# A change to a kernel

A Trainium2 kernel in Tile for eight cores. Each change is traced through the code before it is run; then its result is given, and at the end why.

## The inputs

From the reference program:

~~~python
D_MODEL = 1024
BATCH = 1
SEQ = 512
DEPTH = 1
PLE_DIM = 256
HEAD_DIM = 64
BRANCH_WIDTH = D_MODEL // 2
N_BRANCHES = 3
NSA_HEADS = BRANCH_WIDTH // HEAD_DIM
NSA_KV_GROUPS = 2
NSA_HPG = NSA_HEADS // NSA_KV_GROUPS
NSA_KV_WIDTH = NSA_KV_GROUPS * HEAD_DIM
NSA_GATE_WIDTH = 3 * NSA_HEADS
CMP_BLOCK = 32
CMP_STRIDE = 16
CMP_HIDDEN = 2 * HEAD_DIM
SEL_BLOCK = 64
SEL_TOPK = 16
WINDOW = 512
Q_BLOCK = 128
SG_GROUPS = 8
SG_CHUNK = 128
RWKV_HEADS = BRANCH_WIDTH // HEAD_DIM
DECAY_LORA = 64
AAA_LORA = 64
RK_SHIFT_WIDTH = 3 * BRANCH_WIDTH + DECAY_LORA + AAA_LORA
IN_SIZES = (BRANCH_WIDTH, 6 * NSA_KV_WIDTH, NSA_GATE_WIDTH, BRANCH_WIDTH,
            BRANCH_WIDTH, BRANCH_WIDTH, BRANCH_WIDTH,
            RK_SHIFT_WIDTH, BRANCH_WIDTH, N_BRANCHES * D_MODEL)
N_IN = 7 * BRANCH_WIDTH + 6 * NSA_KV_WIDTH + NSA_GATE_WIDTH + RK_SHIFT_WIDTH + N_BRANCHES * D_MODEL
NORM_EPS = 1e-6
LN_EPS = 1e-5
GN_EPS = 64e-5
MASK_NEG = -1e30
FORCE_BONUS = 1e4
~~~

The reference program's inputs, by name, type and shape, before any split over the cores:

~~~text
x: bfloat16 [1, 512, 1024]
p: bfloat16 [1, 1, 512, 256]
norm_g: bfloat16 [1, 1024]
w_in: bfloat16 [1, 1024, 9112]
cmp_w1: bfloat16 [1, 2, 32, 64, 128]
cmp_w2: bfloat16 [1, 2, 128, 64]
cmp_pe: bfloat16 [1, 2, 32, 64]
sg_ln_g: bfloat16 [1, 512]
sg_ln_b: bfloat16 [1, 512]
sg_w: bfloat16 [1, 8, 128, 128]
sg_b: bfloat16 [1, 8, 128]
rk_mu: bfloat16 [1, 1664]
rk_w0: bfloat16 [1, 512]
rk_w2: bfloat16 [1, 64, 512]
rk_a0: bfloat16 [1, 512]
rk_a2: bfloat16 [1, 64, 512]
rk_kk: bfloat16 [1, 8, 64]
rk_ka: bfloat16 [1, 8, 64]
rk_rk: bfloat16 [1, 8, 64]
rk_lnx_g: bfloat16 [1, 512]
rk_lnx_b: bfloat16 [1, 512]
w_branch: bfloat16 [1, 3, 512, 1024]
w_o: bfloat16 [1, 1024, 1024]
ple_norm_g: bfloat16 [1, 1024]
w_ple_gate: bfloat16 [1, 1024, 1024]
w_ple_proj: bfloat16 [1, 256, 1024]
final_norm_g: bfloat16 [1024]
~~~

## The kernel

This version passes the check below. Parts that the changes do not touch are left out, as marked.

~~~python
import concourse.bass as bass
from concourse import mybir
from concourse.replica_groups import get_cc_xor_peer_info
AF = mybir.ActivationFunctionType
ALU = mybir.AluOpType
AX = mybir.AxisListType
BF = mybir.dt.bfloat16
F32 = mybir.dt.float32
I8 = mybir.dt.int8
U8 = mybir.dt.uint8
GROUP = [list(range(8))]
E_OFF = 38.8
HALF_RATE = 0.5 * 0.6065306597126334
def input_shard_spec():
    ax = ("core_a", "core_b", "hbm")
    return {
        "sg_w": (None, ax, None, None),
        "sg_b": (None, ax, None),
        "rk_kk": (None, ax, None),
        "rk_ka": (None, ax, None),
        "rk_rk": (None, ax, None),
        "rk_w0": (None, ax),
# ... lines 23 to 31 left out
def kernel(tc, ins, outs):
    nc = tc.nc
    V, S, T, G = nc.vector, nc.scalar, nc.tensor, nc.gpsimd
    out = outs[0]
    W = ins["w_in"][0].rearrange("(a p) c -> p a c", p=128)
    with tc.sbuf_pool(name="sb", bufs=1) as sb, tc.sbuf_pool(name="rot", bufs=2) as rot, tc.psum_pool(name="ps", bufs=8) as pp:
# ... lines 38 to 41 left out
        def sbt(name, shape, dt=BF):
            if name in share:
                return sb.tile(shape, dt, name=name, tag=share[name])
            return sb.tile(shape, dt, name=name)
        cnt = [0]
        def ps(shape, dt=F32):
            cnt[0] += 1
            return pp.tile(shape, dt, name=f"ps{cnt[0]}", tag="ps")
# ... lines 50 to 56 left out
        ident = sbt("ident", [128, 128])
        G.memset(ident[:], 1.0)
        G.affine_select(ident[:], ident[:], [[1, 128]], ALU.is_equal, 0.0, base=0, channel_multiplier=-1)
        identf = sbt("identf", [128, 128], F32)
# ... lines 61 to 66 left out
        NB = 9
        vinB = sbt("vinB", [NB, 128])
        mu = ins["rk_mu"][0]
        def dup(src):
            return src.unsqueeze(0).broadcast_to([2, 64]).unsqueeze(0)
        def row(r):
            return vinB[r:r + 1, :].rearrange("a (d c) -> a d c", d=2)
# ... lines 74 to 79 left out
        def wload(dst, off, idx=None):
            nc.sync.dma_start(dst, W[:, :, bass.ds(off + (pid if idx is None else idx) * 64, 64)])
# ... lines 82 to 136 left out
        wO = sbt("wO", [128, 8, 1024])
        def pieces(dst, src, n):
            v = src.rearrange("(r p) c -> p r c", p=128)
            return [nc.sync.dma_start(dst[:, r:r + 1, :], v[:, r:r + 1, :]) for r in range(n)]
        def wbload(n):
            return pieces(wB[n], ins["w_branch"][0, n], 4)
        wbload(1)
        late_loads = wbload(2) + pieces(wO, ins["w_o"][0], 8) + wbload(0)
        wG = [sbt(f"wG{h}", [128, 4, 1024]) for h in range(2)]
        for h in range(2):
            late_loads += pieces(wG[h], ins["w_ple_gate"][0, h * 512:(h + 1) * 512], 4)
        def behind(dma, inst):
            info = mybir.DependencyInfo(mybir.DependencyClass.Sync, mybir.DependencyReason.DATA)
            tc.add_manual_dep(dma.ins, inst.ins.name, info, reason="bulk load behind the statistics exchange")
        vinC = sbt("vinC", [8, 128])
        g3 = sbt("g3", [128, 512])
        nc.sync.dma_start(vinC[:], ins["ple_norm_g"][0].rearrange("(a p) -> a p", p=128))
        for h in range(2):
            nc.sync.dma_start(g3[h * 64:(h + 1) * 64, :], ins["final_norm_g"][h * 512:(h + 1) * 512].partition_broadcast(64))
# ... lines 156 to 164 left out
        zeros = sbt("zeros", [128, 512])
# ... lines 166 to 174 left out
        def pool_consts():
            G.memset(LTd[:], 0.0)
            G.memset(Ld[:], 0.0)
            G.memset(masks[:], 1)
            for i in (0, 1):
                q = masks[:, i, :]
                G.affine_select(q, q, [[-16, 8], [0, 16]], ALU.is_ge, 0, base=0, channel_multiplier=1)
                G.affine_select(q, q, [[16, 8], [0, 16]], ALU.is_ge, 0, base=15, channel_multiplier=-1)
            G.affine_select(masks[:, 0], masks[:, 0], [[1, 128]], ALU.is_gt, 0, base=0, channel_multiplier=-1)
            G.affine_select(masks[:, 1], masks[:, 1], [[-1, 128]], ALU.is_gt, 0, base=0, channel_multiplier=1)
            G.memset(twoI[:], 2.0)
            G.affine_select(twoI[:], twoI[:], [[1, 128]], ALU.is_equal, 0.0, base=0, channel_multiplier=-1)
            G.memset(mask_neg[:], 0.0)
            G.affine_select(mask_neg[:], mask_neg[:], [[-1, 128]], ALU.is_ge, -1e30, base=0, channel_multiplier=1)
            G.memset(cmp_neg[:], 0.0)
            G.affine_select(cmp_neg[:], cmp_neg[:], [[128, 4], [-16, 32]], ALU.is_ge, -1e30, base=-31, channel_multiplier=1)
            G.memset(cmp_ok[:], 1.0)
            G.affine_select(cmp_ok[:], cmp_ok[:], [[128, 4], [-16, 32]], ALU.is_ge, 0.0, base=-31, channel_multiplier=1)
        ms = tc.manual_schedule(engines={mybir.EngineType.PE, mybir.EngineType.Activation, mybir.EngineType.DVE, mybir.EngineType.Pool})
        ms.__enter__()
        normg = sbt("normg", [128, 8], F32)
        png = ps([128, 8], BF)
        T.transpose(png[:], vinA[:], ident[0:8, 0:8])
        V.tensor_copy(normg[:], png[:])
        ssum = sbt("ssum", [128, 4], F32)
# ... lines 200 to 203 left out
        def warm_pe(n, width=512):
            pw = ps([128, 512])
            for _ in range(n):
                T.matmul(pw[:, 0:width], zeros[:, 0:128], zeros[:, 0:width], start=True, stop=True)
        warm_pe(8)
        junk = [[rot.tile([128, 512], BF, name=f"junk{i}{e}", tag=f"junk{e}") for e in range(2)] for i in range(4)]
        for i in range(4):
            S.activation(junk[i][0][:], x_sb[:, i, 0:512], AF.Square, accum_out=ssum[:, i:i + 1])
        def combine(g):
            q = slice(2 * g, 2 * g + 2)
            V.scalar_tensor_tensor(ssum[:, q], ssum[:, q], 1.0 / 1024, ssb[:, q], ALU.mult, ALU.add)
            G.tensor_tensor(rstd[:, q], ssum[:, q], nhalf[:, 0:2], ALU.pow)
        def diags(g):
            for i in (2 * g, 2 * g + 1):
                V.tensor_scalar(diag[:, i, :], ident[:], rstd[:, i:i + 1], None, ALU.mult)
# ... lines 219 to 224 left out
        for g in range(2):
            for kk in range(4):
# ... lines 227 to 233 left out
                if kk % 2 == 0:
                    V.tensor_tensor(dst, ph[:], normg[:, 2 * kk:2 * kk + 2].unsqueeze(2).broadcast_to([128, 2, 256]), ALU.mult)
                    if g == 0 and kk == 0:
                        diags(1)
                else:
                    for e in range(2):
                        S.activation(dst[:, e, :], ph[:, e, :], AF.Copy, scale=normg[:, 2 * kk + e:2 * kk + e + 1])
        pool_consts()
        pvb = ps([128, NB + 1], BF)
        T.transpose(pvb[:, 0:NB], vinB[:], ident[0:NB, 0:NB])
        vec = sbt("vec", [128, NB], F32)
        V.tensor_copy(vec[:], pvb[:, 0:NB])
# ... lines 246 to 252 left out
        V.tensor_scalar(gs[64:128, 1:2], vec[64:128, 7:8], -0.5, 1.0, ALU.mult, ALU.add)
        def proj(pj, w, parts, lo=0, hi=8):
            m = min(w.shape[2], 128)
            for a in range(lo, hi):
                for o in range(0, parts, m):
                    T.matmul(pj[o:o + m, :], w[:, a, :], hT[:, a, :], start=a == 0, stop=a == 7, skip_group_check=True)
        def mix_a(name, col, pj, parts):
            tmp = rot.tile([128, 520], BF, name=name + "_t", tag="mixt")
            V.memset(tmp[0:parts, 7:8], 0.0)
            S.activation(tmp[0:parts, 8:520], pj[0:parts, :], AF.Copy, scale=vec[0:parts, col:col + 1])
            return tmp
        def mix_b(name, col, pj, tmp, parts):
            res = sbt(name, [128, 512])
            V.scalar_tensor_tensor(res[0:parts, :], pj[0:parts, :], omu[0:parts, col:col + 1], tmp[0:parts, 7:519], ALU.mult, ALU.add)
            return res
        def mm(dst, lhs, rhs):
            T.matmul(dst, lhs, rhs, start=True, stop=True)
        def rowb(i):
            return rows[:, i, :].unsqueeze(1).broadcast_to([128, 4, 64])
# ... lines 272 to 282 left out
        def send(n):
            with tc.collective(replica_groups=GROUP, shared_outs=[yr[n][:]], sems=1) as cc:
                (recv,) = cc.sems
                inc = cc.remote_dma_broadcast_einops(yr[n][0:64, 1:9, :], ysend[n][0:64], remote_sem=recv, rearrange="R p S f -> S p R f")
                inc += cc.remote_dma_broadcast_einops(yr[n][64:128, 0:8, :], ysend[n][64:128], remote_sem=recv, rearrange="R p S f -> S p R f")
                cc.wait_inc(recv, inc, acquire=[yr[n][:]])
        def turn(n, y):
            p = ps([128, 4, 128], BF)
            for i in range(4):
                for h in range(2):
                    T.transpose(p[h * 64:(h + 1) * 64, i, :], y[:, i, :], ident[:])
            S.copy(ysend[n][:].rearrange("p (a s) f -> p a (s f)", s=2), p[:])
        def bft(name):
            return sbt(name, [128, 8, 64])
        tl = {}
        mgv = mgr[:].rearrange("p r (m f) -> p (r m) f", m=3)
        def tail_x():
            pxo = ps([128, 8, 64], BF)
            for j in range(8):
# ... lines 302 to 307 left out
            T.transpose(ppt[:, 2, 0:8], vinC[:], ident[0:8, 0:8])
            tl["pT"] = sbt("pT", [128, 2, 64])
            V.tensor_copy(tl["pT"][:], ppt[:, 0:2, :])
            tl["vecC"] = sbt("vecC", [128, 8], F32)
            V.tensor_copy(tl["vecC"][:], ppt[:, 2, 0:8])
            ps2 = tl["pairsum"] = sbt("pairsum", [128, 2, 64], F32)
            for h in range(2):
                G.tensor_tensor(ps2[:, h, :], identf[:, 0:64], identf[:, 64:128], ALU.add)
        def tail_ple():
            ppp = ps([128, 512])
            for k in range(2):
                for h in range(2):
                    T.matmul(ppp[h * 64:(h + 1) * 64, :], tl["pT"][:, k, :], wPP[:, k, h * 512:(h + 1) * 512], start=k == 0, stop=k == 1, skip_group_check=True)
            tl["ple"] = sbt("ple", [128, 512])
            S.copy(tl["ple"][:], ppp[:])
        def pX_init():
            tl["pX"] = [ps([128, 4, 64]) for h in range(2)]
            for h in range(2):
                T.matmul(tl["pX"][h][:], twoI[:], tl["xoT"][:, 4 * h:4 * h + 4, :], start=True, stop=False, skip_group_check=True)
        def zmm(n, h):
            if h == 0 or n != 1:
                tl["z", n, h] = ps([128, 8, 64])
            else:
                tl["z", n, 1] = tl["z", n, 0]
            for j in range(4 * h, 4 * h + 4):
                for r in range(4):
                    T.matmul(tl["z", n, h][:, j, :], wB[n][:, r, j * 128:(j + 1) * 128], yr[n][:, 2 * r + 1, :], start=r == 0, stop=r == 3)
        def zgate(n, h):
            if h == 0:
                tl["t", n] = bft(f"t{n}")
            q = slice(4 * h, 4 * h + 4)
            V.scalar_tensor_tensor(tl["t", n][:, q], mgv[:, 8 * n + 4 * h:8 * n + 4 * h + 4, :], 1.0, tl["z", n, h][:, q], ALU.add, ALU.mult)
        def omm(n, h, last=False):
            for j in range(8):
                for k in range(4 * h, 4 * h + 4):
                    T.matmul(tl["pX"][j // 4][:, j % 4, :], wO[:, k, j * 128:(j + 1) * 128], tl["t", n][:, k, :], start=False, stop=last and k == 7, skip_group_check=True)
        def background():
# ... lines 345 to 348 left out
            def tok_evac(i, pt):
                V.bn_stats(stats[:, i, :], pt[:, 64:128])
                S.activation(tht[:, i, :], pt[:, 256:451], AF.Tanh, scale=0.5)
                V.bn_aggr(mv_st[:, i, :], stats[:, i, :])
                S.copy(tv[:, i, :], pt[:, 0:128])
                V.scalar_tensor_tensor(sil[:, i, :], tht[:, i, 0:192], 1.0, pt[:, 256:448], ALU.add, ALU.mult)
                return S.copy(vx[:, i, :, 0:64], pt[:, 128:256].rearrange("p (b f) -> p b f", b=2))
# ... lines 356 to 388 left out
            yield
            proj(pc, wC, 128, 4, 6)
            yield
            proj(pc, wC, 128, 6, 8)
            yield
            sgm_w = sbt("sgm_w", [128, 128])
            G.affine_select(sgm_w[:], sgw[:], [[-1, 128]], ALU.is_ge, 0.0, base=0, channel_multiplier=1)
            pk = ps([128, 512])
            proj(pk, wS, 128, 0, 2)
            yield
            proj(pk, wS, 128, 2, 4)
            yield
            kcv = sbt("kcv", [128, 32, 16])
            S.copy(kcv[:].rearrange("p a b -> p (a b)"), pc[:])
            kpe = sbt("kpe", [128, 2, 32, 16])
            for o in range(2):
                V.tensor_tensor(kpe[:, o], kcv[:], peT[:, o, :].unsqueeze(1).broadcast_to([128, 32, 16]), ALU.add)
            proj(pk, wS, 128, 4, 6)
            yield
# ... lines 408 to 431 left out
            pos = [None, None]
            sc_t, pr_t, prT_t = {}, {}, {}
            def score(b, i):
                lo, hi = b * 64, (b + 1) * 64
                n = (i + 1) * 128
                sc = sc_t[b, i] = ps([128, 512])
                T.matmul(sc[:, 0:n], qT[lo:hi, i * 128:(i + 1) * 128], kT[lo:hi, 0:n], start=True, stop=False, skip_group_check=True)
                T.matmul(sc[:, n - 128:n], ident[:], mask_neg[:], start=False, stop=True, skip_group_check=True)
            def smax(b, i):
                V.reduce_max(mx[:, b, i:i + 1], sc_t[b, i][:, 0:(i + 1) * 128], axis=AX.X)
                V.tensor_scalar(nmx[:, b, i:i + 1], mx[:, b, i:i + 1], -0.125, None, ALU.mult)
            def expo(b, i):
                n = (i + 1) * 128
                pr = pr_t[b, i] = rot.tile([128, 512], BF, name=f"pr{b}{i}", tag="pr")
                S.activation(pr[:, 0:n], sc_t[b, i][:, 0:n], AF.Exp, bias=nmx[:, b, i:i + 1], scale=0.125)
            def trans(b, i):
                ptr = ps([128, 4, 128], BF)
                for k in range(i + 1):
                    T.transpose(ptr[:, k, :], pr_t[b, i][:, k * 128:(k + 1) * 128], ident[:])
                prT = prT_t[b, i] = rot.tile([128, 4, 128], BF, name=f"prT{b}{i}", tag="prT")
                if (b + i) % 2 == 0 or (b, i) == (1, 0):
                    S.copy(prT[:, 0:i + 1, :], ptr[:, 0:i + 1, :])
                else:
                    V.tensor_copy(prT[:, 0:i + 1, :], ptr[:, 0:i + 1, :])
            def av(b, i):
                if pos[b] is None or (b, i) == (1, 0):
                    pos[b] = ps([128, 4, 66])
                for k in range(i + 1):
                    T.matmul(pos[b][:, i, 0:65], prT_t[b, i][:, k, :], vx[:, k, b, 0:65], start=k == 0, stop=k == i)
            mg = sbt("mg", [128, 8, 3, 64])
            pms = {}
            def mg_mm(m, h):
                if h == 0:
                    pms[m] = ps([128, 512])
                for a in range(4 * h, 4 * h + 4):
                    T.matmul(pms[m][:], wM[:, a, m * 128:(m + 1) * 128], hT[:, a, :], start=a == 0, stop=a == 7)
            def mg_ev(m):
                S.activation(mg[:, :, m, :], pms[m][:].rearrange("p (s f) -> p s f", s=8), AF.Tanh, scale=0.5)
# ... lines 470 to 474 left out
            def sg_stats():
                sums = sbt("sums", [128, 4, 2], F32)
                V.tensor_reduce(sums[:].rearrange("p a b -> p (a b)"), st_all[:].rearrange("p r f -> p f r"), axis=AX.X, op=ALU.add)
                var = sbt("var", [128, 4], F32)
                V.tensor_scalar(mean[:], sums[:, :, 0], 0.125, None, ALU.mult)
                mm2 = sbt("mm2", [128, 4], F32)
                V.tensor_tensor(mm2[:], mean[:], mean[:], ALU.mult)
                V.scalar_tensor_tensor(var[:], sums[:, :, 1], 0.125, mm2[:], ALU.mult, ALU.subtract)
                V.tensor_scalar(var[:], var[:], 0.0, 1e-5, ALU.max, ALU.add)
                G.tensor_tensor(srs[:], var[:], nhalf[:, 0:4], ALU.pow)
            def sg_norm():
                for i in range(4):
                    V.tensor_scalar(vn[:, i, :], tv[:, i, 64:128], mean[:, i:i + 1], srs[:, i:i + 1], ALU.subtract, ALU.mult)
                V.tensor_tensor(vn[:], vn[:], rowb(0), ALU.mult)
                V.tensor_tensor(vn[:], vn[:], rowb(1), ALU.add)
            hids = []
            def cmp_a():
                for v in range(2):
                    hth = sbt(f"hth{v}", [128, 31], F32)
                    S.activation(hth[:], phs[v][:, 0:31], AF.Tanh, scale=0.5)
                    hh = sbt(f"hh{v}", [128, 31], F32)
                    V.scalar_tensor_tensor(hh[:], hth[:], 1.0, phs[v][:, 0:31], ALU.add, ALU.mult)
                    hid = sbt(f"hid{v}", [128, 31])
                    V.tensor_scalar(hid[:], hh[:], 0.5, None, ALU.mult)
                    hids.append(hid)
            kv = {}
            def cmp_b():
                pkc = ps([64, 128])
                mm(pkc[:, 0:31], w2c[:, 0, :], hids[0][:])
                mm(pkc[0:31, 64:128], hids[1][:], w2c[:, 1, :])
                kcmp = kv["k"] = sbt("kcmp", [64, 31])
                V.tensor_copy(kcmp[:], pkc[:, 0:31])
                vcmp = kv["v"] = sbt("vcmp", [31, 64])
                V.tensor_copy(vcmp[:], pkc[0:31, 64:128])
            rsum = sbt("rsum", [128, 3, 4], F32)
            def cmp_c():
                psc = ps([128, 4, 32])
                for i in range(4):
                    mm(psc[:, i, 0:31], qT[0:64, i * 128:(i + 1) * 128], kv["k"][:])
                scm = sbt("scm", [128, 4, 31], F32)
                V.tensor_tensor(scm[:], psc[:, :, 0:31], cmp_neg[:, :, 0:31], ALU.add)
                cmx = sbt("cmx", [128, 4], F32)
                V.reduce_max(cmx[:], scm[:], axis=AX.X)
                V.tensor_tensor(scm[:], scm[:], cmx[:].unsqueeze(2).broadcast_to([128, 4, 31]), ALU.subtract)
                pcx = kv["p"] = sbt("pcx", [128, 4, 31], F32)
                S.activation(pcx[:], scm[:], AF.Exp, scale=0.125)
            def cmp_d():
                V.reduce_sum(rsum[:, 0, :], kv["p"][:], axis=AX.X)
                pcb = kv["pb"] = sbt("pcb", [128, 4, 31])
                G.tensor_tensor(pcb[:], kv["p"][:], cmp_ok[:, :, 0:31], ALU.mult)
            def cmp_e():
                pct = ps([31, 4, 128], BF)
                for i in range(4):
                    T.transpose(pct[:, i, :], kv["pb"][:, i, :], ident[:])
                pcT = kv["pT"] = sbt("pcT", [31, 4, 128])
                S.copy(pcT[:], pct[:])
            def cmp_f():
                poc = kv["o"] = ps([128, 4, 64])
                for i in range(4):
                    mm(poc[:, i, :], kv["pT"][:, i, :], kv["v"][:])
            def sg_out():
                pmx = kv["mx"] = ps([128, 4, 64])
                mm(pmx[:], sgwT[:], vn[:])
            def sg_out2():
                V.scalar_tensor_tensor(y1[:], kv["mx"][:], sgb[:], usg[:], ALU.add, ALU.mult)
# ... lines 540 to 542 left out
            def rb(b):
                return rinv[:, b, :].unsqueeze(2).broadcast_to([128, 4, 64])
            def cmp_g():
                V.reciprocal(rinv[:, 0, :], rsum[:, 0, :])
                V.reciprocal(rinv[:, 1, :], pos[0][:, :, 64])
                V.tensor_tensor(rinv[:, 0:2, :], rinv[:, 0:2, :], gates[:, :, 0:2].rearrange("p a b -> p b a"), ALU.mult)
                V.tensor_tensor(oc[:], kv["o"][:], rb(0), ALU.mult)
            def sel_out():
                V.tensor_tensor(o0[:, 0], pos[0][:, :, 0:64], rb(1), ALU.mult)
                V.tensor_tensor(oc[:], oc[:], o0[:, 0], ALU.add)
                V.tensor_tensor(o0[:, 0], oc[:], sil[:, :, 0:64], ALU.mult)
            def win_out(lo, hi):
                q = slice(lo, hi)
                V.reciprocal(rinv[:, 2, q], pos[1][:, q, 64])
                for i in range(lo, hi):
                    V.scalar_tensor_tensor(o0[:, 1, i], pos[1][:, i, 0:64], rinv[:, 2, i:i + 1], gsil[:, i, :], ALU.mult, ALU.mult)
                V.tensor_tensor(y0[:, q], o0[:, 0, q], o0[:, 1, q], ALU.add)
            def turn0(lo, hi):
                if lo > 0:
                    kv["t"] = ps([128, 4, 128], BF)
                p = kv["t"]
                for i in range(lo, hi):
                    for h in range(2):
                        T.transpose(p[h * 64:(h + 1) * 64, i, :], y0[:, i, :], ident[:])
                o = ysend[0][:].rearrange("p (a s) f -> p a (s f)", s=2)
                V.tensor_copy(o[:, lo:hi], p[:, lo:hi])
            order = [(b, 3 - i) for b in range(2) for i in range(4)]
            def send_mg():
                mg_ev(2)
                with tc.collective(replica_groups=GROUP, shared_outs=[mgr[:]], sems=1) as cc:
                    (recv,) = cc.sems
                    inc = cc.remote_dma_broadcast_einops(mgr[:], mg[:].rearrange("p s m f -> p s (m f)"), remote_sem=recv, rearrange="R p S f -> S p R f")
                    cc.wait_inc(recv, inc, acquire=[mgr[:]])
            def MG(m, h):
                return lambda: mg_mm(m, h)
            extra = {0: [MG(0, 0), cmp_a, sg_stats], 1: [MG(0, 1), cmp_b, sg_norm], 2: [MG(1, 0), lambda: mg_ev(0), sg_out, cmp_c],
                     3: [MG(1, 1), sg_out2, cmp_d], 4: [MG(2, 0), lambda: mg_ev(1), lambda: turn(1, y1), lambda: send(1), cmp_e], 5: [MG(2, 1), send_mg, cmp_f],
                     6: [tail_x], 7: [tail_ple, cmp_g, sel_out], 8: [lambda: zmm(1, 0)],
                     9: [lambda: zmm(1, 1), lambda: win_out(1, 4)],
                     10: [lambda: zmm(2, 0), lambda: turn0(1, 4), lambda: win_out(0, 1), lambda: zgate(1, 0), lambda: zmm(2, 1), lambda: turn0(0, 1)]}
            for t in range(11):
                if t == 1:
                    smax(*order[0])
# ... lines 586 to 590 left out
                    expo(*order[t - 1])
                if 0 <= t - 2 < 8:
                    trans(*order[t - 2])
                for f in extra[t][:t < 9]:
                    f()
                if 0 <= t - 3 < 8:
                    av(*order[t - 3])
                for f in extra[t][t < 9:]:
                    f()
                yield
            send(0)
# ... lines 602 to 611 left out
        def bg(n=1):
            for _ in range(n):
                next(bgen, None)
# ... lines 615 to 632 left out
        pjV = ps([128, 512])
# ... lines 634 to 641 left out
        eT = sbt("eT", [64, 4], F32)
        def scan(c):
            V.tensor_tensor_scan(cs[:, c, :], onesf[:], thw[:, c * 128:(c + 1) * 128], 0.0, ALU.add, ALU.add)
        def exps(g):
            q = slice(2 * g, 2 * g + 2)
            S.activation(e3[:, q], cs[:, q], AF.Exp, bias=cst[:, 1:2], scale=HALF_RATE)
            S.activation(e2[:, q, 2:130], cs[:, q], AF.Exp, bias=cst[:, 0:1], scale=-HALF_RATE)
# ... lines 649 to 652 left out
        exps(0)
        n2 = sbt("n2", [128, 4], F32)
        V.tensor_scalar(n2[:], pn[:], 1e-24, None, ALU.max)
        V.reciprocal(n2[:], n2[:])
        pjR = ps([128, 512])
        proj(pjR, wR, 128, 0, 4)
        pnb = ps([64, 512])
        for c in range(4):
            mm(pnb[:, c * 128:(c + 1) * 128], n2[:, c:c + 1].broadcast_to([128, 64]), identf[:])
        proj(pjR, wR, 128, 4, 8)
        scan(2)
        scan(3)
# ... lines 665 to 667 left out
        KN = sbt("KN", [128, 512])
# ... lines 669 to 672 left out
        BK = sbt("BK", [128, 4, 128])
        AR = sbt("AR", [128, 4, 2, 128])
# ... lines 675 to 683 left out
        def gt(name, w=128):
            return [sbt(f"{name}{g}", [128, 2, w]) for g in range(2)]
        RHS, Loff, LakT, A1T, A2T, A3T, TT = (gt(n) for n in ("RHS", "Loff", "LakT", "A1T", "A2T", "A3T", "TT"))
        L8, X0, X1, X2, WU, N4T = (gt(n) for n in ("L8", "X0", "X1", "X2", "WU", "N4T"))
# ... lines 688 to 690 left out
        BKT = sbt("BKT", [128, 4, 128])
        VT = sbt("VT", [128, 4, 64])
# ... lines 693 to 696 left out
        GR = range(2)
# ... lines 698 to 710 left out
        def s1(g):
            p = ps([128, 2, 2, 128])
            for c in range(2):
                cc = 2 * g + c
                mm(p[:, 0, c, :], LTd[:, cc, :], Ld[:, cc, :])
                mm(p[:, 1, c, :], Ld[:, cc, :], LTd[:, cc, :])
            S.copy(L2[g][:], p[:])
        def s2(g):
            p = ps([128, 2, 2, 128])
            for c in range(2):
                mm(p[:, 0, c, :], L2[g][:, 1, c, :], L2[g][:, 0, c, :])
                mm(p[:, 1, c, :], L2[g][:, 0, c, :], L2[g][:, 1, c, :])
            S.copy(L4[g][:], p[:])
            p = ps([128, 2, 128])
            for c in range(2):
                mm(p[:, c, :], L2[g][:, 0, c, :], A1T[g][:, c, :])
            V.tensor_tensor(A2T[g][:], p[:], A1T[g][:], ALU.add)
        def s3(g):
            p = ps([128, 2, 2, 128])
            for c in range(2):
                mm(p[:, 0, c, :], L4[g][:, 1, c, :], L4[g][:, 0, c, :])
                mm(p[:, 1, c, :], L4[g][:, 0, c, :], A2T[g][:, c, :])
            S.copy(L8[g][:], p[:, 0])
            V.tensor_tensor(A3T[g][:], p[:, 1], A2T[g][:], ALU.add)
        def s4(g):
            p = ps([128, 2, 128])
            for c in range(2):
                mm(p[:, c, :], L8[g][:, c, :], A3T[g][:, c, :])
            V.tensor_tensor(TT[g][:], p[:], A3T[g][:], ALU.add)
        def s5(g):
            p = ps([128, 2, 2, 128])
            for c in range(2):
                mm(p[:, 0, c, :], TT[g][:, c, :], Loff[g][:, c, :])
                mm(p[:, 1, c, :], Loff[g][:, c, :], TT[g][:, c, :])
            N1[g] = sbt(f"N1{g}", [128, 2, 2, 128])
            S.copy(N1[g][:], p[:])
            p = ps([128, 2, 128])
            for c in range(2):
                mm(p[:, c, :], TT[g][:, c, :], RHS[g][:, c, :])
            V.tensor_copy(X0[g][:], p[:])
        def s6(g):
            p = ps([128, 2, 2, 128])
            for c in range(2):
                mm(p[:, 0, c, :], N1[g][:, 1, c, :], N1[g][:, 0, c, :])
                mm(p[:, 1, c, :], N1[g][:, 0, c, :], N1[g][:, 1, c, :])
            N2[g] = sbt(f"N2{g}", [128, 2, 2, 128])
            S.copy(N2[g][:], p[:])
            p = ps([128, 2, 128])
            for c in range(2):
                mm(p[:, c, :], N1[g][:, 1, c, :], X0[g][:, c, :])
            V.tensor_tensor(X1[g][:], p[:], X0[g][:], ALU.add)
        def s7(g):
            p = ps([128, 2, 2, 128])
            for c in range(2):
                mm(p[:, 0, c, :], N2[g][:, 0, c, :], N2[g][:, 1, c, :])
                mm(p[:, 1, c, :], N2[g][:, 1, c, :], X1[g][:, c, :])
            S.copy(N4T[g][:], p[:, 0])
            V.tensor_tensor(X2[g][:], p[:, 1], X1[g][:], ALU.add)
        def s8(g):
            p = ps([128, 2, 128])
            for c in range(2):
                mm(p[:, c, :], N4T[g][:, c, :], X2[g][:, c, :])
            V.tensor_tensor(WU[g][:], p[:], X2[g][:], ALU.add)
        rkk = sbt("rkk", [128, 512])
        yadd = sbt("yadd", [128, 4, 64])
        ymul = sbt("ymul", [128, 4, 64])
        bon = sbt("bon", [128, 4], F32)
        def bonus_0():
            G.tensor_scalar(rkk[64:128, :], Fm[64:128, :], vec[64:128, 8:9], None, ALU.mult)
            G.tensor_tensor(rkk[64:128, :], rkk[64:128, :], mR[64:128, :], ALU.mult)
        def bonus_a():
            pbo = ps([128, 4])
            for c in range(4):
                mm(pbo[:, c:c + 1], rkk[64:128, c * 128:(c + 1) * 128], ones[64:128, 0:1])
            V.tensor_copy(bon[:], pbo[:])
        def bonus_b():
            G.tensor_tensor(ymul[:], hsil[:], rowb(2), ALU.mult)
            G.tensor_tensor(yadd[:], VT[:], bon[:].unsqueeze(2).broadcast_to([128, 4, 64]), ALU.mult)
            G.tensor_tensor(yadd[:], yadd[:], rowb(3), ALU.add)
            G.tensor_tensor(yadd[:], yadd[:], hsil[:], ALU.mult)
        bg(3)
        for g in GR:
            front(g)
        bg(3)
        for g in GR:
            s1(g)
        mV = mix_b("mV", 3, pjV, tmpV, 64)
        qT = sbt("qT", [128, 512])
        S.copy(qT[64:128, :], pjV[64:128, :])
        S.copy(qT[0:64, :], pjV[64:128, :])
        pbt = ps([128, 4, 128], BF)
        for c in range(4):
            T.transpose(pbt[:, c, :], BK[:, c, :], ident[:])
        bg(3)
        for g in GR:
            s2(g)
        mR = mix_b("mR", 2, pjR, tmpR, 128)
# ... lines 808 to 822 left out
        V.tensor_copy(VT[:], pav[:, 1])
        for g in GR:
            V.tensor_copy(RHS[g][:, :, 0:64], pav[:, 0, 2 * g:2 * g + 2, :])
        V.tensor_tensor(AR[:, :, 1, :], mR[:].rearrange("p (c t) -> p c t", c=4), e2[:, :, 2:130], ALU.mult)
        bg(3)
        for g in GR:
            s4(g)
        for g in GR:
            plv = ps([128, 2, 64])
            for c in range(2):
                mm(plv[:, c, :], LakT[g][:, c, :], VT[:, 2 * g + c, :])
            S.copy(RHS[g][:, :, 64:128], plv[:])
        bg(3)
        for g in GR:
            s5(g)
        MrbT, MrkT, Mraw = gt("MrbT"), gt("MrkT"), [sbt(f"Mraw{g}", [128, 2, 2, 128]) for g in range(2)]
# ... lines 839 to 853 left out
        bg(3)
        for g in GR:
            s8(g)
        bg(3)
        pC = ps([64, 4, 64])
        T.matmul(pC[:], zeros[:, 0:64], zeros[:, 0:256], start=True, stop=False, skip_group_check=True)
        pY = ps([128, 4, 64])
        T.matmul(pY[:], zeros[:, 0:128], zeros[:, 0:256], start=True, stop=False, skip_group_check=True)
        for c in range(4):
            T.matmul(pY[:, c, :], MrkT[c // 2][:, c % 2, :], VT[:, c, :], start=False, stop=False, skip_group_check=True)
        for c in range(3):
            T.matmul(pC[:, c, :], BKT[:, c, 64:128], VT[:, c, :], start=False, stop=False, skip_group_check=True)
        GT = sbt("GT", [64, 4, 64], F32)
        RwT = [sbt(f"RwT{g}", [64, 2, 128]) for g in GR]
        idf64 = identf[0:64, 0:64].unsqueeze(1)
        for g in GR:
            n = 2 - g
            pGR = ps([64, 512])
            pG = pGR[:, 0:128].rearrange("p (a b) -> p a b", a=2)
            pRw = pGR[:, 256:512].rearrange("p (a b) -> p a b", a=2)
            for c in range(n):
                mm(pG[:, c, :], WU[g][:, c, 0:64], BKT[:, 2 * g + c, 0:64])
            for c in range(n):
                T.matmul(pC[:, 2 * g + c, :], BKT[:, 2 * g + c, 0:64], WU[g][:, c, 64:128], start=False, stop=g == 0 and c == 0, skip_group_check=True)
            for c in range(2):
                mm(pRw[:, c, :], WU[g][:, c, 0:64], MrbT[g][:, c, :])
            V.tensor_tensor(GT[:, 2 * g:2 * g + n, :], pG[:, 0:n, :], idf64.broadcast_to([64, n, 64]), ALU.add)
            V.tensor_tensor(RwT[g][:], pRw, AR[0:64, 2 * g:2 * g + 2, 1, :], ALU.add)
            for c in range(2):
                T.matmul(pY[:, 2 * g + c, :], MrbT[g][:, c, :], WU[g][:, c, 64:128], start=False, stop=g == 0 and c == 0, skip_group_check=True)
        Stf = sbt("Stf", [64, 4, 64], F32)
        Stb = sbt("Stb", [64, 4, 64])
        yst = sbt("yst", [128, 4, 6], F32)
        ymv = sbt("ymv", [128, 4, 2], F32)
        yve = sbt("yve", [128, 4], F32)
        yrs = sbt("yrs", [128, 4], F32)
        yn = sbt("yn", [128, 4, 64], F32)
        y2 = sbt("y2", [128, 4, 64])
        def state(c):
            if c > 0:
                T.matmul(pC[:, c, :], GT[:, c, :], Stf[:, c, :], start=False, stop=True, skip_group_check=True)
            S.activation(Stf[:, c + 1, :], pC[:, c, :], AF.Copy, scale=eT[:, c:c + 1])
            S.activation(Stb[:, c + 1, :], pC[:, c, :], AF.Copy, scale=eT[:, c:c + 1])
        def out_mm(c):
            T.matmul(pY[:, c, :], RwT[c // 2][:, c % 2, :], Stb[:, c, :], start=False, stop=True, skip_group_check=True)
        def norm_a():
            for c in range(4):
                V.bn_stats(yst[:, c, :], pY[:, c, :])
            for c in range(4):
                V.bn_aggr(ymv[:, c, :], yst[:, c, :])
            V.tensor_scalar(yve[:], ymv[:, :, 1], 64e-5, None, ALU.add)
            G.tensor_tensor(yrs[:], yve[:], nhalf[:, 0:4], ALU.pow)
            V.tensor_tensor(yn[:], pY[:], ymv[:, :, 0:1].broadcast_to([128, 4, 64]), ALU.subtract)
        def norm_b():
            V.tensor_tensor(yn[:], yn[:], yrs[:].unsqueeze(2).broadcast_to([128, 4, 64]), ALU.mult)
            G.tensor_tensor(yn[:], yn[:], ymul[:], ALU.mult)
            G.tensor_tensor(y2[:], yn[:], yadd[:], ALU.add)
        state(0)
        bg(1)
        state(1)
# ... lines 914 to 926 left out
        HJ = [slice(4 * h, 4 * h + 4) for h in range(2)]
        def vb(lo):
            return tl["vecC"][:, lo:lo + 4].unsqueeze(2).broadcast_to([128, 4, 64])
        ple, pX = tl["ple"], tl["pX"]
# ... lines 931 to 933 left out
        omm(0, 0)
        omm(0, 1, last=True)
        x1g, sq1, x1b = bft("x1g"), bft("sq1"), bft("x1b")
        for h in range(2):
            V.tensor_tensor(x1g[:, HJ[h]], pX[h][:], vb(4 * h), ALU.mult)
            S.activation(sq1[:, HJ[h]], pX[h][:], AF.Square)
        pg = ps([128, 512])
        ps1 = ps([128, 2])
        def gmm(k):
            for h in range(2):
                T.matmul(pg[h * 64:(h + 1) * 64, :], x1g[:, k, :], wG[k // 4][:, k % 4, h * 512:(h + 1) * 512], start=k == 0, stop=k == 7, skip_group_check=True)
        for k in range(4):
            gmm(k)
        for j in range(8):
            for h in range(2):
                T.matmul(ps1[h * 64:(h + 1) * 64, 0:1], sq1[:, j, :], ones[:, 0:1], start=j == 0, stop=j == 7, skip_group_check=True)
        v1 = sbt("v1", [128, 1], F32)
        V.tensor_scalar(v1[:], ps1[:, 0:1], 4.0 / 1024, 16e-6, ALU.mult, ALU.add)
        r1 = sbt("r1", [128, 1], F32)
        G.tensor_tensor(r1[:], v1[:], nhalf[:, 0:1], ALU.pow)
        S.copy(x1b[:, HJ[0]], pX[0][:])
        V.tensor_copy(x1b[:, HJ[1]], pX[1][:])
        for k in range(4, 8):
            gmm(k)
        pxT = ps([128, 512], BF)
        for j in range(8):
            h = j // 4
            T.transpose(pxT[h * 64:(h + 1) * 64, (j % 4) * 128:(j % 4 + 1) * 128], x1b[:, j, :], ident[:])
        tg, ug, X2, Xp, X2g, fin = (sbt(n, [128, 512]) for n in ("tg", "ug", "X2t", "Xp", "X2g", "fin"))
        ssx = sbt("ssx", [128, 2], F32)
        HC = [slice(256 * h, 256 * h + 256) for h in range(2)]
        for h in range(2):
            S.activation(tg[:, HC[h]], pg[:, HC[h]], AF.Tanh, scale=r1[:])
            V.tensor_tensor(Xp[:, HC[h]], pxT[:, HC[h]], ple[:, HC[h]], ALU.add)
        for h in range(2):
            V.tensor_tensor(ug[:, HC[h]], tg[:, HC[h]], ple[:, HC[h]], ALU.mult)
        for h in range(2):
            V.tensor_tensor(X2[:, HC[h]], Xp[:, HC[h]], ug[:, HC[h]], ALU.add)
            sqo = sq1[:].rearrange("p a b -> p (a b)")[:, HC[h]]
            if h == 0:
                S.activation(sqo, X2[:, HC[h]], AF.Square, accum_out=ssx[:, h:h + 1])
            else:
                V.tensor_tensor_reduce(sqo, X2[:, HC[h]], X2[:, HC[h]], 1.0, 0.0, ALU.mult, ALU.add, ssx[:, h:h + 1])
        ps2 = ps([128, 2])
        for h in range(2):
            T.matmul(ps2[:, 0:1], tl["pairsum"][:].rearrange("p a b -> p (a b)"), ssx[:, h:h + 1], start=h == 0, stop=h == 1)
        v2 = sbt("v2", [128, 1], F32)
        V.tensor_tensor(X2g[:], X2[:], g3[:], ALU.mult)
        V.tensor_scalar(v2[:], ps2[:, 0:1], 1.0 / 1024, 4e-6, ALU.mult, ALU.add)
        r2 = sbt("r2", [128, 1], F32)
        G.tensor_tensor(r2[:], v2[:], nhalf[:, 0:1], ALU.pow)
        V.tensor_scalar(fin[:], X2g[:], r2[:], None, ALU.mult)
        ms.__exit__(None, None, None)
# ... lines 987 to 1000 left out
~~~

## The check

Each version is built for the chip and then run in the instruction-level simulator with its race detector on. The run must end, and the outputs must be finite and agree with the reference within bounds. A version can fail by a data race, a semaphore race, a deadlock, NaN or inf, wrong values, a read of memory that it has not written, or a refusal by the build. The simulator fills memory that was never written with NaN and refuses most reads of bytes that still belong to an earlier tile. Tile gives a tile its slot at its first write; tiles of one tag take their slots in the order in which the code first writes them, while other ready work may be reordered; a deadlock over slots is found when the kernel is built.

## Change 1, to the kernel above

~~~diff
--- before.py
+++ after.py
@@ -143,8 +143,8 @@
         wbload(1)
         late_loads = wbload(2) + pieces(wO, ins["w_o"][0], 8) + wbload(0)
         wG = [sbt(f"wG{h}", [128, 4, 1024]) for h in range(2)]
-        for h in range(2):
-            late_loads += pieces(wG[h], ins["w_ple_gate"][0, h * 512:(h + 1) * 512], 4)
+        late_loads += pieces(wG[0], ins["w_ple_gate"][0, 0:512], 4)
+        last_loads = pieces(wG[1], ins["w_ple_gate"][0, 512:1024], 4)
         def behind(dma, inst):
             info = mybir.DependencyInfo(mybir.DependencyClass.Sync, mybir.DependencyReason.DATA)
             tc.add_manual_dep(dma.ins, inst.ins.name, info, reason="bulk load behind the statistics exchange")
@@ -190,6 +190,17 @@
             G.affine_select(cmp_neg[:], cmp_neg[:], [[128, 4], [-16, 32]], ALU.is_ge, -1e30, base=-31, channel_multiplier=1)
             G.memset(cmp_ok[:], 1.0)
             G.affine_select(cmp_ok[:], cmp_ok[:], [[128, 4], [-16, 32]], ALU.is_ge, 0.0, base=-31, channel_multiplier=1)
+        qz = sbt("qz", [128, 2, 512])
+        kcmp = sbt("kcmp", [128, 31])
+        RwT = [sbt(f"RwT{g}", [128, 2, 128]) for g in range(2)]
+        Stb = sbt("Stb", [128, 4, 64])
+        def pool_zeros():
+            G.memset(qz[64:128, 0, :], 0.0)
+            G.memset(qz[0:64, 1, :], 0.0)
+            G.memset(kcmp[64:128, :], 0.0)
+            for g in range(2):
+                G.memset(RwT[g][64:128], 0.0)
+            G.memset(Stb[64:128], 0.0)
         ms = tc.manual_schedule(engines={mybir.EngineType.PE, mybir.EngineType.Activation, mybir.EngineType.DVE, mybir.EngineType.Pool})
         ms.__enter__()
         normg = sbt("normg", [128, 8], F32)
@@ -239,6 +250,7 @@
                     for e in range(2):
                         S.activation(dst[:, e, :], ph[:, e, :], AF.Copy, scale=normg[:, 2 * kk + e:2 * kk + e + 1])
         pool_consts()
+        pool_zeros()
         pvb = ps([128, NB + 1], BF)
         T.transpose(pvb[:, 0:NB], vinB[:], ident[0:NB, 0:NB])
         vec = sbt("vec", [128, NB], F32)
@@ -313,6 +325,7 @@
             ps2 = tl["pairsum"] = sbt("pairsum", [128, 2, 64], F32)
             for h in range(2):
                 G.tensor_tensor(ps2[:, h, :], identf[:, 0:64], identf[:, 64:128], ALU.add)
+            G.tensor_scalar(ps2[:], ps2[:], 1.0 / 1024, None, ALU.mult)
         def tail_ple():
             ppp = ps([128, 512])
             for k in range(2):
@@ -391,6 +404,8 @@
             yield
             proj(pc, wC, 128, 6, 8)
             yield
+            kcv = sbt("kcv", [128, 32, 16])
+            S.copy(kcv[:].rearrange("p a b -> p (a b)"), pc[:])
             sgm_w = sbt("sgm_w", [128, 128])
             G.affine_select(sgm_w[:], sgw[:], [[-1, 128]], ALU.is_ge, 0.0, base=0, channel_multiplier=1)
             pk = ps([128, 512])
@@ -398,8 +413,6 @@
             yield
             proj(pk, wS, 128, 2, 4)
             yield
-            kcv = sbt("kcv", [128, 32, 16])
-            S.copy(kcv[:].rearrange("p a b -> p (a b)"), pc[:])
             kpe = sbt("kpe", [128, 2, 32, 16])
             for o in range(2):
                 V.tensor_tensor(kpe[:, o], kcv[:], peT[:, o, :].unsqueeze(1).broadcast_to([128, 32, 16]), ALU.add)
@@ -432,10 +445,9 @@
             pos = [None, None]
             sc_t, pr_t, prT_t = {}, {}, {}
             def score(b, i):
-                lo, hi = b * 64, (b + 1) * 64
                 n = (i + 1) * 128
                 sc = sc_t[b, i] = ps([128, 512])
-                T.matmul(sc[:, 0:n], qT[lo:hi, i * 128:(i + 1) * 128], kT[lo:hi, 0:n], start=True, stop=False, skip_group_check=True)
+                T.matmul(sc[:, 0:n], qz[:, b, i * 128:(i + 1) * 128], kT[:, 0:n], start=True, stop=False, skip_group_check=True)
                 T.matmul(sc[:, n - 128:n], ident[:], mask_neg[:], start=False, stop=True, skip_group_check=True)
             def smax(b, i):
                 V.reduce_max(mx[:, b, i:i + 1], sc_t[b, i][:, 0:(i + 1) * 128], axis=AX.X)
@@ -452,7 +464,10 @@
                 if (b + i) % 2 == 0 or (b, i) == (1, 0):
                     S.copy(prT[:, 0:i + 1, :], ptr[:, 0:i + 1, :])
                 else:
-                    V.tensor_copy(prT[:, 0:i + 1, :], ptr[:, 0:i + 1, :])
+                    ev = V.tensor_copy(prT[:, 0:i + 1, :], ptr[:, 0:i + 1, :])
+                    if (b, i) == (1, 2):
+                        for d in last_loads:
+                            behind(d, ev)
             def av(b, i):
                 if pos[b] is None or (b, i) == (1, 0):
                     pos[b] = ps([128, 4, 66])
@@ -502,15 +517,14 @@
                 pkc = ps([64, 128])
                 mm(pkc[:, 0:31], w2c[:, 0, :], hids[0][:])
                 mm(pkc[0:31, 64:128], hids[1][:], w2c[:, 1, :])
-                kcmp = kv["k"] = sbt("kcmp", [64, 31])
-                V.tensor_copy(kcmp[:], pkc[:, 0:31])
+                V.tensor_copy(kcmp[0:64, :], pkc[:, 0:31])
                 vcmp = kv["v"] = sbt("vcmp", [31, 64])
                 V.tensor_copy(vcmp[:], pkc[0:31, 64:128])
             rsum = sbt("rsum", [128, 3, 4], F32)
             def cmp_c():
                 psc = ps([128, 4, 32])
                 for i in range(4):
-                    mm(psc[:, i, 0:31], qT[0:64, i * 128:(i + 1) * 128], kv["k"][:])
+                    mm(psc[:, i, 0:31], qz[:, 0, i * 128:(i + 1) * 128], kcmp[:])
                 scm = sbt("scm", [128, 4, 31], F32)
                 V.tensor_tensor(scm[:], psc[:, :, 0:31], cmp_neg[:, :, 0:31], ALU.add)
                 cmx = sbt("cmx", [128, 4], F32)
@@ -577,9 +591,9 @@
                 return lambda: mg_mm(m, h)
             extra = {0: [MG(0, 0), cmp_a, sg_stats], 1: [MG(0, 1), cmp_b, sg_norm], 2: [MG(1, 0), lambda: mg_ev(0), sg_out, cmp_c],
                      3: [MG(1, 1), sg_out2, cmp_d], 4: [MG(2, 0), lambda: mg_ev(1), lambda: turn(1, y1), lambda: send(1), cmp_e], 5: [MG(2, 1), send_mg, cmp_f],
-                     6: [tail_x], 7: [tail_ple, cmp_g, sel_out], 8: [lambda: zmm(1, 0)],
+                     6: [tail_x], 7: [tail_ple], 8: [lambda: zmm(1, 0)],
                      9: [lambda: zmm(1, 1), lambda: win_out(1, 4)],
-                     10: [lambda: zmm(2, 0), lambda: turn0(1, 4), lambda: win_out(0, 1), lambda: zgate(1, 0), lambda: zmm(2, 1), lambda: turn0(0, 1)]}
+                     10: [lambda: zmm(2, 0), lambda: turn0(1, 4), lambda: zgate(1, 0), lambda: win_out(0, 1), lambda: zmm(2, 1), lambda: turn0(0, 1)]}
             for t in range(11):
                 if t == 1:
                     smax(*order[0])
@@ -591,10 +605,13 @@
                     expo(*order[t - 1])
                 if 0 <= t - 2 < 8:
                     trans(*order[t - 2])
-                for f in extra[t][:t < 9]:
-                    f()
+                if t < 9:
+                    extra[t][0]()
                 if 0 <= t - 3 < 8:
                     av(*order[t - 3])
+                if t == 6:
+                    cmp_g()
+                    sel_out()
                 for f in extra[t][t < 9:]:
                     f()
                 yield
@@ -653,12 +670,13 @@
         exps(0)
         n2 = sbt("n2", [128, 4], F32)
         V.tensor_scalar(n2[:], pn[:], 1e-24, None, ALU.max)
-        V.reciprocal(n2[:], n2[:])
+        n2b = sbt("n2b", [128, 4])
+        V.reciprocal(n2b[:], n2[:])
         pjR = ps([128, 512])
         proj(pjR, wR, 128, 0, 4)
         pnb = ps([64, 512])
         for c in range(4):
-            mm(pnb[:, c * 128:(c + 1) * 128], n2[:, c:c + 1].broadcast_to([128, 64]), identf[:])
+            mm(pnb[:, c * 128:(c + 1) * 128], n2b[:, c:c + 1].broadcast_to([128, 64]), ident[:])
         proj(pjR, wR, 128, 4, 8)
         scan(2)
         scan(3)
@@ -795,9 +813,6 @@
         for g in GR:
             s1(g)
         mV = mix_b("mV", 3, pjV, tmpV, 64)
-        qT = sbt("qT", [128, 512])
-        S.copy(qT[64:128, :], pjV[64:128, :])
-        S.copy(qT[0:64, :], pjV[64:128, :])
         pbt = ps([128, 4, 128], BF)
         for c in range(4):
             T.transpose(pbt[:, c, :], BK[:, c, :], ident[:])
@@ -827,6 +842,8 @@
         bg(3)
         for g in GR:
             s4(g)
+        for h in range(2):
+            S.copy(qz[h * 64:(h + 1) * 64, h, :], pjV[64:128, :])
         for g in GR:
             plv = ps([128, 2, 64])
             for c in range(2):
@@ -856,15 +873,12 @@
             s8(g)
         bg(3)
         pC = ps([64, 4, 64])
-        T.matmul(pC[:], zeros[:, 0:64], zeros[:, 0:256], start=True, stop=False, skip_group_check=True)
         pY = ps([128, 4, 64])
-        T.matmul(pY[:], zeros[:, 0:128], zeros[:, 0:256], start=True, stop=False, skip_group_check=True)
         for c in range(4):
-            T.matmul(pY[:, c, :], MrkT[c // 2][:, c % 2, :], VT[:, c, :], start=False, stop=False, skip_group_check=True)
+            T.matmul(pY[:, c, :], MrkT[c // 2][:, c % 2, :], VT[:, c, :], start=c == 0, stop=False, skip_group_check=True)
         for c in range(3):
-            T.matmul(pC[:, c, :], BKT[:, c, 64:128], VT[:, c, :], start=False, stop=False, skip_group_check=True)
+            T.matmul(pC[:, c, :], BKT[:, c, 64:128], VT[:, c, :], start=c == 0, stop=False, skip_group_check=True)
         GT = sbt("GT", [64, 4, 64], F32)
-        RwT = [sbt(f"RwT{g}", [64, 2, 128]) for g in GR]
         idf64 = identf[0:64, 0:64].unsqueeze(1)
         for g in GR:
             n = 2 - g
@@ -878,22 +892,23 @@
             for c in range(2):
                 mm(pRw[:, c, :], WU[g][:, c, 0:64], MrbT[g][:, c, :])
             V.tensor_tensor(GT[:, 2 * g:2 * g + n, :], pG[:, 0:n, :], idf64.broadcast_to([64, n, 64]), ALU.add)
-            V.tensor_tensor(RwT[g][:], pRw, AR[0:64, 2 * g:2 * g + 2, 1, :], ALU.add)
+            V.tensor_tensor(RwT[g][0:64], pRw, AR[0:64, 2 * g:2 * g + 2, 1, :], ALU.add)
+        for g in GR:
             for c in range(2):
                 T.matmul(pY[:, 2 * g + c, :], MrbT[g][:, c, :], WU[g][:, c, 64:128], start=False, stop=g == 0 and c == 0, skip_group_check=True)
         Stf = sbt("Stf", [64, 4, 64], F32)
-        Stb = sbt("Stb", [64, 4, 64])
         yst = sbt("yst", [128, 4, 6], F32)
         ymv = sbt("ymv", [128, 4, 2], F32)
         yve = sbt("yve", [128, 4], F32)
         yrs = sbt("yrs", [128, 4], F32)
         yn = sbt("yn", [128, 4, 64], F32)
         y2 = sbt("y2", [128, 4, 64])
+        ynb = sbt("ynb", [128, 4, 64])
         def state(c):
             if c > 0:
                 T.matmul(pC[:, c, :], GT[:, c, :], Stf[:, c, :], start=False, stop=True, skip_group_check=True)
             S.activation(Stf[:, c + 1, :], pC[:, c, :], AF.Copy, scale=eT[:, c:c + 1])
-            S.activation(Stb[:, c + 1, :], pC[:, c, :], AF.Copy, scale=eT[:, c:c + 1])
+            S.activation(Stb[0:64, c + 1, :], pC[:, c, :], AF.Copy, scale=eT[:, c:c + 1])
         def out_mm(c):
             T.matmul(pY[:, c, :], RwT[c // 2][:, c % 2, :], Stb[:, c, :], start=False, stop=True, skip_group_check=True)
         def norm_a():
@@ -905,9 +920,9 @@
             G.tensor_tensor(yrs[:], yve[:], nhalf[:, 0:4], ALU.pow)
             V.tensor_tensor(yn[:], pY[:], ymv[:, :, 0:1].broadcast_to([128, 4, 64]), ALU.subtract)
         def norm_b():
-            V.tensor_tensor(yn[:], yn[:], yrs[:].unsqueeze(2).broadcast_to([128, 4, 64]), ALU.mult)
-            G.tensor_tensor(yn[:], yn[:], ymul[:], ALU.mult)
-            G.tensor_tensor(y2[:], yn[:], yadd[:], ALU.add)
+            V.tensor_tensor(ynb[:], yn[:], yrs[:].unsqueeze(2).broadcast_to([128, 4, 64]), ALU.mult)
+            V.tensor_tensor(ynb[:], ynb[:], ymul[:], ALU.mult)
+            V.tensor_tensor(y2[:], ynb[:], yadd[:], ALU.add)
         state(0)
         bg(1)
         state(1)
@@ -937,13 +952,15 @@
         for h in range(2):
             V.tensor_tensor(x1g[:, HJ[h]], pX[h][:], vb(4 * h), ALU.mult)
             S.activation(sq1[:, HJ[h]], pX[h][:], AF.Square)
-        pg = ps([128, 512])
+        pg = [ps([128, 256]) for n in range(2)]
         ps1 = ps([128, 2])
-        def gmm(k):
-            for h in range(2):
-                T.matmul(pg[h * 64:(h + 1) * 64, :], x1g[:, k, :], wG[k // 4][:, k % 4, h * 512:(h + 1) * 512], start=k == 0, stop=k == 7, skip_group_check=True)
-        for k in range(4):
-            gmm(k)
+        def gmm(n, lo, hi):
+            for k in range(lo, hi):
+                for h in range(2):
+                    T.matmul(pg[n][h * 64:(h + 1) * 64, :], x1g[:, k, :], wG[k // 4][:, k % 4, h * 512 + n * 256:h * 512 + n * 256 + 256], start=k == 0, stop=k == 7, skip_group_check=True)
+        gmm(0, 0, 4)
+        V.tensor_copy(x1b[:, HJ[1]], pX[1][:])
+        S.copy(x1b[:, HJ[0]], pX[0][:])
         for j in range(8):
             for h in range(2):
                 T.matmul(ps1[h * 64:(h + 1) * 64, 0:1], sq1[:, j, :], ones[:, 0:1], start=j == 0, stop=j == 7, skip_group_check=True)
@@ -951,35 +968,30 @@
         V.tensor_scalar(v1[:], ps1[:, 0:1], 4.0 / 1024, 16e-6, ALU.mult, ALU.add)
         r1 = sbt("r1", [128, 1], F32)
         G.tensor_tensor(r1[:], v1[:], nhalf[:, 0:1], ALU.pow)
-        S.copy(x1b[:, HJ[0]], pX[0][:])
-        V.tensor_copy(x1b[:, HJ[1]], pX[1][:])
-        for k in range(4, 8):
-            gmm(k)
+        gmm(0, 4, 8)
         pxT = ps([128, 512], BF)
         for j in range(8):
             h = j // 4
             T.transpose(pxT[h * 64:(h + 1) * 64, (j % 4) * 128:(j % 4 + 1) * 128], x1b[:, j, :], ident[:])
+        gmm(1, 0, 8)
         tg, ug, X2, Xp, X2g, fin = (sbt(n, [128, 512]) for n in ("tg", "ug", "X2t", "Xp", "X2g", "fin"))
         ssx = sbt("ssx", [128, 2], F32)
         HC = [slice(256 * h, 256 * h + 256) for h in range(2)]
         for h in range(2):
-            S.activation(tg[:, HC[h]], pg[:, HC[h]], AF.Tanh, scale=r1[:])
+            S.activation(tg[:, HC[h]], pg[h][:], AF.Tanh, scale=r1[:])
             V.tensor_tensor(Xp[:, HC[h]], pxT[:, HC[h]], ple[:, HC[h]], ALU.add)
         for h in range(2):
             V.tensor_tensor(ug[:, HC[h]], tg[:, HC[h]], ple[:, HC[h]], ALU.mult)
-        for h in range(2):
             V.tensor_tensor(X2[:, HC[h]], Xp[:, HC[h]], ug[:, HC[h]], ALU.add)
             sqo = sq1[:].rearrange("p a b -> p (a b)")[:, HC[h]]
-            if h == 0:
-                S.activation(sqo, X2[:, HC[h]], AF.Square, accum_out=ssx[:, h:h + 1])
-            else:
-                V.tensor_tensor_reduce(sqo, X2[:, HC[h]], X2[:, HC[h]], 1.0, 0.0, ALU.mult, ALU.add, ssx[:, h:h + 1])
+            S.activation(sqo, X2[:, HC[h]], AF.Square, accum_out=ssx[:, h:h + 1])
         ps2 = ps([128, 2])
-        for h in range(2):
-            T.matmul(ps2[:, 0:1], tl["pairsum"][:].rearrange("p a b -> p (a b)"), ssx[:, h:h + 1], start=h == 0, stop=h == 1)
+        T.matmul(ps2[:], tl["pairsum"][:].rearrange("p a b -> p (a b)"), ssx[:], start=True, stop=True)
         v2 = sbt("v2", [128, 1], F32)
         V.tensor_tensor(X2g[:], X2[:], g3[:], ALU.mult)
-        V.tensor_scalar(v2[:], ps2[:, 0:1], 1.0 / 1024, 4e-6, ALU.mult, ALU.add)
+        ss2 = sbt("ss2", [128, 2], F32)
+        V.tensor_copy(ss2[:, 0:1], ps2[:, 0:1])
+        V.scalar_tensor_tensor(v2[:], ps2[:, 1:2], 4e-6, ss2[:, 0:1], ALU.add, ALU.add)
         r2 = sbt("r2", [128, 1], F32)
         G.tensor_tensor(r2[:], v2[:], nhalf[:, 0:1], ALU.pow)
         V.tensor_scalar(fin[:], X2g[:], r2[:], None, ALU.mult)
~~~

### Trace

1. Hunks in diff order:
 - Loads: `wG[1]` pieces leave `late_loads` for `last_loads`.
 - Hoisted tiles: `qz` [128,2,512], `kcmp` [128,31], `RwT`, `Stb` at 128 partitions, with `pool_zeros`.
 - `pairsum` scaled by 1/1024.
 - `kcv` copied earlier from `pc`.
 - `score` and `cmp_c` contract over 128 partitions through `qz`.
 - `last_loads` go behind the copy in `trans(1,2)`.
 - `cmp_g`, `sel_out` move from t=7 to t=6; `zgate(1,0)` and `win_out(0,1)` swap.
 - `n2b` bf16; the `qT` copies become `qz` copies after `s4`.
 - Zero matmuls on `pC` and `pY` go; the `pY` loop splits.
 - `norm_b` writes `ynb` on DVE.
 - Tail: `pg` in two banks, `x1b` copies earlier, both squares on ACT, one `ps2` matmul, `ss2`.

2. Can `last_loads` hang? `(b + i) % 2` for (1,2) is 1, and it is not (1,0), so the else branch binds `ev` and four pieces are tied to it, at t=7. `tail_x` at t=6 needs `vinC`, whose sync load is written after the `wG[1]` pieces. A strict code order on SP would close a cycle. But `manual_schedule` names PE, Activation, DVE and Pool only, so SP work is ordered by readiness: a load that depends on `ev` is not ready until `ev` is placed, while `vinC` and `g3` need nothing. `ev` itself does not need `wG[1]`, whose first reader is `gmm(0, 4, 8)` in the tail. No cycle follows.

3. Who writes `qz` before `score`? Pool zeroes `qz[64:128, 0]` and `qz[0:64, 1]`; the copies with h=0 and h=1 fill `qz[0:64, 0]` and `qz[64:128, 1]` from `pjV[64:128, :]`. The four parts cover the tile. For b=0 the upper half contributes 0 × `kT[64:128]`, finite since the old b=1 scores read those rows. `cmp_c` multiplies zeroed `qz[64:128, 0]` by zeroed `kcmp[64:128]`; `kcmp[0:64]` comes from `cmp_b` at t=1, one trip before `cmp_c` at t=2.

4. Is the copy after `s4` early enough in code order? At t=10 `zmm(2, 0)` reads `yr[2]`, which depends on `y2` from `norm_b`, defined after `bg(3)` before `pC`. So t=10 lies after the state chain has begun. Counting back, the `bg(3)` before `pC` and the one before `s8` hold six steps of `background`, and the `bg(3)` before `s5` plus left-out calls hold earlier ones. If the left-out part has two `bg(3)` and the state chain holds t=9 and t=10, trip 0 lands around `s7`. The exact count is partly left out; the printed lines put no `score` ahead of `s4`.

5. Does `pjV` hold its PSUM slot too long? It stays live across s2 to s4. `pjR` is also live until `mR` after `s2`. Within a stage, the s-tiles are released by copies in the same stage. `pc` is released one or two trips earlier by the moved `kcv`. Nothing printed shows eight tiles held at once; `score` tiles do not exist yet. The remaining long-lived background tiles are partly left out.

6. Loop by hand. t=0: `extra[0][0]`, then the rest, as before. t=3: `MG(1,1)`, `av(0,3)`, then the rest. t=6: `tail_x`, `av(0,0)`, the last of `pos[0]`, then `cmp_g` reads `pos[0][:, :, 64]` and `kv["o"]` from t=5. `pos[0]` is complete. t=10: slice `[False:]` runs everything after `av(1,0)`. `zgate(1,0)` now precedes `win_out(0,1)` on DVE; it waits for `mgr` (sent at t=5) and `z[1,0]`, all from earlier sends, not from `send(0)`. `turn0(0,1)` still follows `win_out(0,1)`.

7. Do `pC` and `pY` keep their sums without zeroing? The Trainium skill's PSUM page says that a matmul starting a group clears the bits over the whole bank on the written quadrants, and later ones overwrite where clear. `pY` c=0 writes 128 partitions, clearing the bank; c=1..3 overwrite; `MrbT` terms add. `pC` c=0 does the same on 64 partitions, c=1,2 overwrite. `pC[:, 3]` is never written, but `state` writes `c + 1` in a tile of four, so c ≤ 2 and it is never read. No second starting matmul enters either bank.

8. `RwT` and `Stb`: lower halves come from the add and from `state`, upper halves are zeroed over all four chunks. `Stb[:, 0]` lower is unwritten, as before; chunk 0 of `pY` is closed with `stop=g == 0 and c == 0`, so `out_mm` is meant for c=1..3. Whether `share` names any hoisted tile is in lines 38 to 41, which are left out.

9. `n2b`: reciprocal of 1e-24 or more rounded to bf16 keeps the exponent range; no accumulation occurs in it. Both matmul operands, `n2b` and `ident`, are now bf16. A relative error near 2^-9 matches the other bf16 operands. `ynb` similarly rounds a normalised value before a bf16 `y2`.

10. Tail. Each `pg[n]` takes its own bank. Columns `h * 512 + n * 256` on rows of h match the old `pg[h rows, n*256...]`, and `HC[h]` reads `pg[h]`. `gmm(0)` starts at k=0 and resumes at k=4 after the `ps1` groups, which sit in another bank. Live tiles `pX` twice, `pg` twice, `ps1`, `pxT`, `ps2` make seven at most.

11. `ps2[:, 0:2]` receives pair sums already scaled by 1/1024. `v2` = column 1 + 4e-6 + column 0, the old value. A DVE instruction may take one PSUM tensor, per the same skill page; `ss2` in SBUF supplies the second, so the operand rule holds. `ssx` accumulates in bf16 on ACT for h=1 as h=0 already did. `sq1` is overwritten only after the `ps1` matmuls, an overlap that Tile orders.

12. Space grows by about 1.6 KiB per partition (`qz` against `qT`, `ynb`, small tiles); the total cannot be formed.

13. No step ended in a failure. The riskiest new access is the 128-row read of `qz` in `score`, closed by `S.copy(qz[h * 64:(h + 1) * 64, h, :], pjV[64:128, :])` with the two memsets. The residual risks are a slot cycle from the longer `pjV` life and the unseen `share` tags. The forecast is a pass.

Verdict before the run: it passes the check (chance of passing: 80 in 100).

### Result

The version was refused by the build.

~~~text
ValueError: Not accumulating in float32! This might be a precision bug. Fix or silence `with nc.allow_low_precision(reason=...):`
~~~

## Trying a fix

The build refuses a result kept below float32. The message names no line. `n2b = sbt("n2b", [128, 4])` takes the default BF, and `V.reciprocal(n2b[:], n2[:])` writes straight to it; before the change the same reciprocal wrote the F32 tile `n2`. The other sums that the change touches stay wide: `ssx`, `pairsum`, `ss2` and `v2` are F32, as are the PSUM tiles `ps2` and `pg`, and the printed reductions are untouched. That leaves the reciprocal as the likely origin; step 9 weighed only its rounding. The repair can form the reciprocal in F32 and round afterwards. Doing it in place in `n2`, then copying to `n2b`, keeps the bf16 operands of the `pnb` matmul. No other printed line that the change adds writes a reciprocal or reduction in bf16.

~~~diff
--- before.py
+++ after.py
@@ -672,5 +672,6 @@
         V.tensor_scalar(n2[:], pn[:], 1e-24, None, ALU.max)
         n2b = sbt("n2b", [128, 4])
-        V.reciprocal(n2b[:], n2[:])
+        V.reciprocal(n2[:], n2[:])
+        V.tensor_copy(n2b[:], n2[:])
         pjR = ps([128, 512])
         proj(pjR, wR, 128, 0, 4)
~~~

The reciprocal again writes F32, as in the passing kernel, and a plain copy does the rounding before `pnb` reads `n2b`. The patch adds one DVE instruction and no tile. The refusal came while the code was being traced, so later faults may still be hidden: a PSUM slot cycle from `pjV` living past `s4`, hoisted tiles named in the left-out `share`, or values off through the bf16 rounding of `n2b` and `ynb`. A pass is more likely than not. Chance of passing: 75 in 100.

The patched version passed the check.

The run confirms that a float32 reciprocal followed by a copy passes the build and the check; the patched version was not run on a chip. The patch removes the refusal and keeps the bf16 operands of the `pnb` matmul. It gives up writing `n2b` in one DVE instruction, and the result is still rounded to bf16. The Trainium skill's VectorE page says that the engine computes in float32, so the refused line too would have rounded only its output: the patch quiets the builder's check and makes the values no more precise. The text before the run calls the printed reductions untouched, which is false: the change replaces `V.tensor_tensor_reduce` by an `S.activation` with `accum_out`. Its accumulator output is still the F32 tile `ssx`. The feared slot cycle, `share` clash and rounding error did not fail the check.

## Why change 1 failed

The builder's low-precision check covers `reciprocal`, although an elementwise reciprocal sums nothing. That rule comes from the refusal together with the repair, which changes only this instruction's output, adds the copy and then passes. Before the change the output was `n2`, declared with `F32`, and that protected the line. The declaration of `rinv` is left out, so the other printed reciprocals do not decide the matter.

On a chip. The build refuses this version, so no program exists and nothing reaches a chip.

The trace in hindsight. Step 9 went wrong. It says of `n2b` that "no accumulation occurs in it" and closes on arithmetic, without asking whether the build checks the output type of an instruction that sums nothing. The check counts a refusal by the build as a failure, and the printed `dt=BF` default showed that a float32 output had become bf16. Which instructions the low-precision check covers is not printed, so the code showed the place, not the certainty.

Step 11 says "`ssx` accumulates in bf16 on ACT for h=1 as h=0 already did". That is false: `ssx` is declared with `F32`, so both accumulator outputs are float32. The slip decided nothing, since the patched version keeps both squares on ACT and passes.

Step 4's trip count leaned on guesses about left-out calls and decided nothing.

To carry over. When a change makes the output of `V.reciprocal` bf16, by an explicit type or by a default such as `dt=BF`, check it against the builder's low-precision check even though the instruction adds nothing up.
